# A change to a kernel

A Trainium2 kernel in raw Bass. Each change is traced through the code before it is run; then its result is given, and at the end why.

## The inputs

From the reference program:

~~~python
D_MODEL = 1024
BATCH = 1
SEQ = 256
DEPTH = 1
DEC_BATCH = 8
DEC_SEQ = 1
PAST_LEN = 2048
PAGE_SIZE = 128
N_META = 16
RET_HEADS = 4
RET_DK = 128
RET_DV = 256
RET_QK = RET_HEADS * RET_DK
RET_V = RET_HEADS * RET_DV
CHUNK = 128
LEAD_PAD = (-N_META) % CHUNK
ROPE_BASE = 10000.0
POOL_WINDOWS = (2, 4, 8, 16)
POOL_GROUPS = 4
POOL_GROUP_DIM = D_MODEL // 8
POOL_WIDTH = POOL_GROUPS * POOL_GROUP_DIM
POOL_BUF = max(POOL_WINDOWS) - 1
N_EXPERTS = 32
TOP_K = 4
D_FF = D_MODEL
SWIGLU_LIMIT = 7.0
SWIGLU_ALPHA = 1.702
MOE_BLOCK = 128
EPS = 1e-6
IN_WIDTHS = (RET_QK, RET_QK, RET_V, RET_V, POOL_WIDTH, D_MODEL, D_MODEL)
IN_TOTAL = sum(IN_WIDTHS)
IN_SPLITS = tuple(int(s) for s in np.cumsum(IN_WIDTHS)[:-1])
kernel_name = "gated_retention_pool_moe_step"
_drawn_inputs = setup_inputs
def setup_inputs(seed: int = 0) -> dict:
    key = jax.random.key(seed)
    ks = jax.random.split(key, 24)
    f32 = jnp.float32
    nrm = lambda k, shape, s: jax.random.normal(k, shape, f32) * s
    return {
        "x_prompt": nrm(ks[0], (BATCH, SEQ, D_MODEL), 1.0),
        "x_sample": nrm(ks[1], (DEC_BATCH, DEC_SEQ, D_MODEL), 1.0),
        "state_ret": nrm(ks[2], (DEPTH, DEC_BATCH, RET_HEADS, RET_DK, RET_DV), 0.5),
        "state_pool": nrm(ks[3], (DEPTH, DEC_BATCH, POOL_BUF, POOL_WIDTH), 1.0),
        "meta_tokens": nrm(ks[4], (N_META, D_MODEL), 1.0),
        "norm_mix": 1.0 + nrm(ks[5], (DEPTH, D_MODEL), 0.05),
        "w_in": nrm(ks[6], (DEPTH, D_MODEL, IN_TOTAL), D_MODEL ** -0.5),
        "ret_gn": 1.0 + nrm(ks[7], (DEPTH, RET_V), 0.05),
        "pool_w": nrm(ks[8], (DEPTH, POOL_GROUPS, POOL_GROUP_DIM, POOL_GROUP_DIM), POOL_GROUP_DIM ** -0.5),
        "pool_scale": 1.0 + nrm(ks[9], (DEPTH, POOL_WIDTH), 0.05),
        "w_ret_branch": nrm(ks[10], (DEPTH, RET_V, D_MODEL), RET_V ** -0.5),
        "w_pool_branch": nrm(ks[11], (DEPTH, POOL_WIDTH, D_MODEL), POOL_WIDTH ** -0.5),
        "w_out": nrm(ks[12], (DEPTH, D_MODEL, D_MODEL), D_MODEL ** -0.5),
        "norm_ffn": 1.0 + nrm(ks[13], (DEPTH, D_MODEL), 0.05),
        "w_router": nrm(ks[14], (DEPTH, D_MODEL, N_EXPERTS), D_MODEL ** -0.5),
        "b_router": nrm(ks[15], (DEPTH, N_EXPERTS), 0.01),
        "w_gate_up": nrm(ks[16], (DEPTH, N_EXPERTS, D_MODEL, 2 * D_FF), D_MODEL ** -0.5),
        "b_gate_up": nrm(ks[17], (DEPTH, N_EXPERTS, 2 * D_FF), 0.02),
        "w_down": nrm(ks[18], (DEPTH, N_EXPERTS, D_FF, D_MODEL), D_FF ** -0.5),
        "b_down": nrm(ks[19], (DEPTH, N_EXPERTS, D_MODEL), 0.02),
        "norm_final": 1.0 + nrm(ks[20], (D_MODEL,), 0.05),
    }
def setup_inputs(seed=0):
    import zlib
    import numpy as np
    out = dict(_drawn_inputs(seed))
    spreads = {}
    factors = {'b_gate_up': 5.648, 'b_down': 6.54}
    for name, (base, spread) in spreads.items():
        noise = np.random.default_rng([zlib.crc32(name.encode()), seed]).standard_normal(out[name].shape)
        drawn = base * np.exp(spread * noise) if base else spread * noise
        out[name] = __import__('jax').numpy.asarray(drawn.astype(out[name].dtype))
    for name, factor in factors.items():
        out[name] = (out[name] * factor).astype(out[name].dtype)
    return out
~~~

## The kernel

This version passes the check below. Parts that the changes do not touch are left out, as marked.

~~~python
from contextlib import ExitStack
import numpy as np
import concourse.bass as bass
from concourse import mybir
F32 = mybir.dt.float32
F32R = mybir.dt.float32r
I32 = mybir.dt.int32
U32 = mybir.dt.uint32
ALU = mybir.AluOpType
ACT = mybir.ActivationFunctionType
AX = mybir.AxisListType
P = 128
D = 1024
KD = D // P
NPR, NS, NM = 256, 8, 16
NT = NPR + NS
# ... lines 17 to 21 left out
NE = 32
TOPK = 4
CAP = 64
NPASS = -(-NT // CAP)
NPAIR = NE // 2
# ... lines 27 to 30 left out
UNIT = 2048
SLOT = 2 * UNIT
RING = 6
KC = KD // 2
# ... lines 35 to 44 stand in the diff
N_IN = len(PROJ)
T_POOL, T_YB, T_YA, T_OUT, T_END = 44, 48, 56, 64, 72
AUX_BANKS = {}
AUX_AFTER = {n: [] for n in range(-1, T_END)}
# ... lines 49 to 73 left out
    last = 0
# ... lines 75 to 132 left out
def build(nc, ins, outs):
# ... lines 134 to 136 left out
    with ExitStack() as ctx:
        def sem(name):
            return ctx.enter_context(nc.semaphore(name))
        mixer_only = ExitStack()
        def sb(name, n, dt=F32, where=ctx):
            return where.enter_context(nc.sbuf_tensor(name, [P, n], dt))
# ... lines 143 to 145 left out
        def slot(s):
            return ring[:, s * SLOT:(s + 1) * SLOT]
# ... lines 148 to 169 left out
        ident, ones = const("ident"), const("ones")
        z_T = sb("z_T", KD * NT).rearrange("p (k t) -> p k t", k=KD)
        y_T = z_T
# ... lines 173 to 188 left out
        ffn_pairs = small[:, 128:136]
# ... lines 190 to 230 left out
        x_T = sb("x_T", KD * P).rearrange("p (k j c) -> p k j c", k=KD, j=2)
        act_T = sb("act_T", 2 * KD * CAP).rearrange("p (j k c) -> p j k c", j=2, k=KD)
        h_raw = sb("h_raw", 2 * D).rearrange("p (j f) -> p j f", j=2)
        hg, hu, hs = (sb(n, KD * CAP).rearrange("p (m c) -> p m c", m=KD) for n in ("hg", "hu", "hs"))
        out_hi, out_lo = sb("out_hi", D, F32R), sb("out_lo", D, F32R)
        one_hot, pair_hot, gated = (sb(n, 3 * P).rearrange("p (t j c) -> p t j c", t=3, j=2)
                                    for n in ("one_hot", "pair_hot", "gated"))
        w_final = sb("w_final", D)
# ... lines 239 to 248 stand in the diff
        def y_tok(t):
            return banks((0, 2, 6)[t], 2)
        Y_HALVES = [(n, t) for n in range(2) for t in (2, 0, 1)]
        x_in = [sem(f"x_in{t}") for t in range(3)]
        ident_in, consts_in, rows_in, hist_in, misc_in, final_in = (
            sem(n) for n in ("ident_in", "consts_in", "rows_in", "hist_in", "misc_in", "final_in"))
        wmix_in = [sem(f"wmix_in{s}") for s in range(MIX_SLOTS)]
        state_in = [sem(f"state_in{s}") for s in range(4)]
        state_out = [sem(f"state_out{s}") for s in range(4)]
        expert_in = [sem(f"expert_in{s}") for s in range(RING)]
# ... lines 259 to 276 left out
        dve_step, act_step, pool_step = sem("dve_step"), sem("act_step"), sem("pool_step")
        used, half_done = sem("used"), sem("half_done")
        one_hot_ready, pair_hot_ready, gated_ready, gathered, x_ready = (
            sem(n) for n in ("one_hot_ready", "pair_hot_ready", "gated_ready", "gathered", "x_ready"))
        raw_ready, hidden_turned, hidden_took, silu_ready, act_ready = (
            sem(n) for n in ("raw_ready", "hidden_turned", "hidden_took", "silu_ready", "act_ready"))
        gate_biased, gate_clipped, up_clipped = sem("gate_biased"), sem("gate_clipped"), sem("up_clipped")
        down_half, out_ready, out_split, hot_ready = (sem(n) for n in ("down_half", "out_ready", "out_split", "hot_ready"))
        gates_turned, g_T_ready, g_b_ready, scattered, y_added = (
# ... lines 286 to 291 stand in the diff
        class Steps:
            def __init__(self, eng, s):
                self.eng, self.s, self.n, self.base = eng, s, 0, 0
            def __call__(self, ins):
# ... lines 296 to 301 left out
            if n < T_YB:
                eng.wait_ge(act_took, n + 1)
            else:
                eng.wait_ge(dve_took, n - T_YB + 1)
# ... lines 306 to 337 stand in the diff
            w_in = ins["w_in"].rearrange("l (k p) n -> p (l k) n", p=P)
            w_pb = ins["w_pool_branch"].rearrange("l (k p) n -> p (l k) n", p=P)
            w_ret = ins["w_ret_branch"].rearrange("l (k p) n -> p (l k) n", p=P)
            w_out = ins["w_out"].rearrange("l (k p) n -> p (l k) n", p=P)
            for t in range(2):
                sp.dma_start(tok[:, t, :], x_prompt[0, t * P:(t + 1) * P, :]).then_inc(x_in[t], 16)
            sp.wait_ge(cleared, 2)
            sp.dma_start(tok[0:NS, 2, :], x_sample.rearrange("b s d -> (b s) d")).then_inc(x_in[2], 16)
            sp.dma_start(tok[NS:NS + NM, 2, :], meta).then_inc(x_in[2], 16)
            def mix_chunk(i):
# ... lines 348 to 352 left out
                if kind == "in":
                    cols = PROJ[c] * P
                    src = w_in[:, :, cols:cols + 2 * P]
                    dst = dst.rearrange("p (k n) -> p k n", k=KD)
                elif kind == "pb":
                    src = w_pb[:, :, c * 512:c * 512 + 512]
                    dst = dst.rearrange("p (k n) -> p k n", k=PG)
                else:
                    src = (w_ret if kind == "ret" else w_out)[:, :, c * 256:c * 256 + 256]
# ... lines 362 to 370 left out
            for s in range(4):
                sp.wait_ge(state_out[s], 32)
            sp.wait_ge(stored, 16 * 3)
            for s in range(2, 4):
                load_chunk(sp, HEAD, None, s)
            for i in range(C_PB, len(CHUNKS)):
                mix_chunk(i)
            for s in range(2):
                sp.wait_ge(tile_done, last_tile(len(CHUNKS) - MIX_SLOTS + 2 * s + 1) + 1)
# ... lines 380 to 400 stand in the diff
            sp.wait_ge(y_out, 16 * 3)
            sp.wait_ge(stored, 16 * 3)
            sp.wait_ge(ret_out, 16)
            for s in range(4):
                sp.wait_ge(state_out[s], 32)
        @block.gpsimd
        def _(pool):
# ... lines 408 to 438 left out
            for g, w in enumerate(WINDOWS):
                pool.wait_ge(act_took, P0 + g + 1)
                src, lag = p_ext[:, g], 1
                for i in range(g + 1):
# ... lines 443 to 446 left out
                    src, lag = dst, 2 * lag
# ... lines 448 to 487 left out
        def _(pe):
            mm = pe.matmul
            def aux(a):
# ... lines 491 to 493 left out
                kind, bank = a[0], AUX_BANKS[a][0]
                if kind == "v":
                    j = a[1]
                    pe.wait_ge(act_took, V0 + j + 1)
                    src = v_T[:, j % 2]
# ... lines 499 to 501 left out
                elif kind == "k":
                    j = a[1]
                    pe.wait_ge(roped, j + 1)
                    src = k_T[:, j]
# ... lines 506 to 571 left out
            def add_logits(d):
                pe.wait_ge(dve_took, T_OUT + d - T_YB + 1)
                for t in (0, 2, 1):
                    c0, n = TILES[t]
# ... lines 576 to 666 left out
            mm(psum[:, 2, 0:3 * NE], before, chosen.rearrange("p t e -> p (t e)"), start=True, stop=False)
            mm(psum[:, 2, NE:3 * NE].rearrange("p (t e) -> p t e", t=2), ones, chosen[:, 0:1].broadcast_to([P, 2, NE]),
               start=False, stop=False)
            mm(psum[:, 2, 2 * NE:3 * NE], ones, chosen[:, 1], start=False, stop=True).then_inc(placed, 1)
            keep_busy(3, 1)
            def count_tokens():
# ... lines 673 to 686 stand in the diff
                    x = x_T[:, 2 * k + i, 1 - j]
                    gate, up = (slot(s)[:, i * UNIT + a + n * 512:i * UNIT + a + (n + 1) * 512] for a in (0, D))
                    first, final = k == 0 and i == 0, k == KC - 1 and i == 1
                    mm(psum[0:CAP, 2 * j + n], x, gate, start=first, stop=final)
                    last = mm(psum[CAP:P, 2 * j + n], x, up, start=first, stop=final)
                    if final and n == 0:
# ... lines 693 to 711 stand in the diff
                    if m % 4 == 0:
                        pe.wait_ge(raw_ready, 2 * NE * r + 4 * p + 2 * j + 1 + m // 4)
                    f0 = m // 2 * 2 * P + m % 2
                    last = pe.transpose(psum[:, 6 + m // 4, (m % 4) * P:(m % 4 + 1) * P],
                                        h_raw[:, j, f0:f0 - m % 2 + 2 * P:2], ident)
                last.then_inc(hidden_turned, 1)
            def gather(r, g, half, bank):
                if half == 0:
                    pe.wait_ge(one_hot_ready, GATHERS * r + g + 1)
                for k in range(4 * half, 4 * half + 4):
                    d0 = k // 2 * 2 * P + k % 2
                    for t in range(3):
                        last = mm(psum[:, bank + half, (k % 4) * P:(k % 4 + 1) * P],
                                  normed[:, t, d0:d0 - k % 2 + 2 * P:2],
                                  one_hot[:, t].rearrange("p j c -> p (j c)"), start=t == 0, stop=t == 2)
                last.then_inc(gathered, 1)
# ... lines 728 to 732 left out
            def turn_gated(r, p, bank):
                pe.wait_ge(gated_ready, NPAIR * r + p + 1)
                for t in range(3):
                    last = pe.transpose(psum[:, bank, t * P:(t + 1) * P], gated[:, t].rearrange("p j c -> p (j c)"), ident)
                last.then_inc(gated_turned, 1)
            def scatter(r, s, tiles, bias=False):
                for d in tiles:
                    if d >= 2:
                        pe.wait_ge(y_added, ADDS * r + KD * s + d)
                    o, c = psum[:, 6 + d % 2, 0:NT], slice(d * P, (d + 1) * P)
                    if bias:
                        mm(o, b_dn[0:NE, c], g_b[0:NE, :], start=True, stop=True).then_inc(scattered, 1)
                    else:
                        mm(o, out_hi[:, c], hot_T[:, :], start=True, stop=False)
                        mm(o, out_lo[:, c], hot_T[:, :], start=False, stop=True).then_inc(scattered, 1)
            def turn_y(t):
# ... lines 749 to 759 stand in the diff
            def one_pass(r, known=None):
                if known is None:
                    pe.wait_ge(xn_ready, 3)
                gather(r, 0, 0, 4)
                gather(r, 0, 1, 4)
                if known is None:
# ... lines 766 to 772 stand in the diff
                turn_hidden(r, 0, 0)
                gather(r, 1, 0, 0)
                gather(r, 1, 1, 0)
                pe.wait_ge(g_b_ready, r + 1)
                for c in range(KC, 2 * KC):
                    if c == KC + 1:
# ... lines 779 to 828 stand in the diff
                with pe.Fori(0, NPASS - 1) as past:
                    r = past + 1
# ... lines 831 to 843 stand in the diff
            A = nc.scalar.activation
            act_e.dma_start(consts[:, 0:EARLY], ins["consts"][:, 0:EARLY]).then_inc(ident_in, 16)
            for o, name, n in ((0, "norm_mix", 8), (8, "ret_gn", 8), (16, "pool_scale", 4), (20, "norm_ffn", 8)):
                act_e.dma_start(rows[o:o + n, 0:P], ins[name].rearrange("l (a p) -> (l a) p", p=P)).then_inc(rows_in, 16)
            act_e.wait_ge(cleared, 1)
            step(A(small[:, 1:2], small[:, 0:1], ACT.Sqrt))
            for t in range(3):
                act_e.wait_ge(x_in[t], 32 if t == 2 else 16)
# ... lines 852 to 905 left out
            def exponents():
                act_e.wait_ge(neg_ready, 1)
                for t, (_, n) in enumerate(TILES):
                    A(expd[0:n, t], logits[0:n, t], ACT.Exp, bias=neg_top[0:n, t:t + 1]).then_inc(exp_ready, 1)
                A(sumsq[0:1, 0:1], sumsq[0:1, 0:1], ACT.Silu).then_inc(out_split, 1)
            def take_hidden(r, p, j, last):
                act_e.wait_ge(half_done, NE * r + 2 * p + j + 1)
                nc.scalar.copy(h_raw[:, j, 0:512], psum[:, 2 * j]).then_inc(raw_ready, 1)
                act_e.wait_ge(used, last + 1)
                nc.scalar.copy(h_raw[:, j, 512:D], psum[:, 2 * j + 1]).then_inc(raw_ready, 1)
# ... lines 916 to 930 stand in the diff
            def one_pass(r, known=None):
                if known is None:
# ... lines 933 to 958 stand in the diff
                c = slice(n * 512, (n + 1) * 512)
                act_e.wait_ge(y_full, i + 1)
                A(y_squares[t][0:rows_n, c], y_tok(t)[0:rows_n, c], ACT.Square,
                  accum_out=y_sums[0:rows_n, 3 * n + t:3 * n + t + 1]).then_inc(y_sq, 1)
            act_e.wait_ge(y_summed, 1)
            A(rms, y_sum, ACT.Sqrt, bias=const("eps")[:, 0:1], scale=1.0 / D).then_inc(y_rms, 1)
            act_e.wait_ge(y_rstd, 1)
            A(normed[0:NS, 2], normed[0:NS, 2], ACT.Copy, scale=rstd[0:NS, 2:3]).then_inc(y_s_ready, 1)
# ... lines 967 to 969 left out
        def _(dve):
            V = nc.vector
            step = Steps(dve, dve_step)
            def aux(a):
                i = AUX_AT[a]
                dve.wait_ge(aux_done, i + 1)
                kind, bank = a[0], AUX_BANKS[a][0]
# ... lines 977 to 1149 left out
            def choose_first():
                V.tensor_tensor(one_hot[:, :, 1], iota[:, :, 0], place[:, :, 1:2].broadcast_to([P, 3, CAP]),
                                ALU.is_equal).then_inc(one_hot_ready, 1)
            def take_x(r, g, bank):
                for half in range(2):
                    k = slice(4 * half, 4 * half + 4)
                    dve.wait_ge(gathered, 2 * GATHERS * r + 2 * g + 1 + half)
                    V.tensor_tensor(x_T[:, k].rearrange("p k j c -> p k (j c)"),
# ... lines 1158 to 1163 stand in the diff
                    dve.wait_ge(gathered, 2 * GATHERS * r + 1 + half)
                    V.tensor_tensor(x_T[:, k, 1], psum[:, 4 + half].rearrange("p (k j c) -> p k j c", k=4, j=2)[:, :, 1],
                                    ffn_pairs[:, k].rearrange("p (k c) -> p k c", c=1).broadcast_to([P, 4, CAP]),
                                    ALU.mult).then_inc(x_ready, 1)
            dve.wait_ge(zeroed, 7)
            choose_first()
            for t, (_, n) in enumerate(TILES):
                last = V.tensor_scalar(neg_top[0:n, t:t + 1], top[0:n, t, 0:1], -1.0, None, ALU.mult)
# ... lines 1172 to 1192 left out
            V.tensor_tensor(gates[:, :, :], gates[:, :, :],
                            gate_rec.rearrange("p (t a) -> p t a", a=1).broadcast_to([P, 3, NE]),
                            ALU.mult).then_inc(gates_ready, 1)
            dve.wait_ge(gates_ready, 1)
            V.tensor_scalar(gates_s[:, :, :], gates[:, :, :], 1.0 / ALPHA, None, ALU.mult).then_inc(y_added, 1)
            dve.wait_ge(y_added, 1)
            def bias(e, m0):
                return b_gu[:, bass.ds(e, 1), m0:m0 + KD].rearrange("p a (m c) -> p (a m) c", c=1).broadcast_to(
                    [P, KD, CAP])
# ... lines 1202 to 1216 stand in the diff
                V.tensor_tensor(gated, pair_hot, gates_s[:, :, bass.ds(2 * p, 2)].rearrange(
                    "p t (j c) -> p t j c", c=1).broadcast_to([P, 3, 2, CAP]), ALU.mult).then_inc(gated_ready, 1)
            def before_silu(r, p, j):
                e, n = 2 * p + j, NE * r + 2 * p + j
                turned = banks(6, 2).rearrange("p (m s c) -> p m s c", m=KD, s=2)
                dve.wait_ge(hidden_turned, n + 1)
                V.tensor_tensor(hg, turned[:, :, 0], bias(e, 0), ALU.add).then_inc(gate_biased, 1)
                V.tensor_tensor(hu, turned[:, :, 1], bias(e, KD), ALU.add).then_inc(hidden_took, 1)
                dve.wait_ge(gate_biased, n + 1)
# ... lines 1226 to 1236 stand in the diff
                    V.tensor_tensor(y_T[:, d], y_T[:, d], psum[:, 6 + d % 2, 0:NT], ALU.add).then_inc(y_added, 1)
            def load_passes():
                dve.wait_ge(passes_ready, 1)
                return dve.value_load(passes_i[0:1, 0:1], min_val=1, max_val=NPASS)
            def one_pass(r, known=None):
# ... lines 1242 to 1268 stand in the diff
                with dve.Fori(0, NPASS - 1) as past:
                    r = past + 1
                    with dve.If(passes > r):
                        V.tensor_scalar(place[:, :, :], place[:, :, :], float(CAP), None, ALU.subtract).then_inc(
                            place_ready, 1)
# ... lines 1274 to 1280 stand in the diff
            for i, (n, t) in enumerate(Y_HALVES):
                rows_n = TILES[t][1]
                c = slice(n * 512, (n + 1) * 512)
                dve.wait_ge(y_sq, i + 1)
                if i == 5:
                    V.tensor_tensor(y_sum, y_sums[:, 0:3], y_sums[:, 3:6], ALU.add).then_inc(y_summed, 1)
                V.tensor_tensor(normed[0:rows_n, t, c], y_tok(t)[0:rows_n, c], w_final[0:rows_n, c], ALU.mult).then_inc(
# ... lines 1288 to 1310 left out
~~~

## The check

Each version is built for the chip and then run in the instruction-level simulator with its race detector on. The run must end, and the outputs must be finite and agree with the reference within bounds. A version can fail by a data race, a semaphore race, a deadlock, NaN or inf, wrong values, a read of memory that it has not written, or a refusal by the build. The simulator fills memory that was never written with NaN and refuses most reads of bytes that still belong to an earlier tile.

## Change 1, to the kernel above

~~~diff
--- before.py
+++ after.py
@@ -35,10 +35,10 @@
 HEAD = [(0, "gu", k) for k in range(KC)] + [(1, "gu", k) for k in range(KC)]
 DOWN = [(0, "dn", q) for q in range(KC)]
 BODY = [(0, "gu", k) for k in range(KC)] + DOWN + [(1, "gu", k) for k in range(KC)]
-TAIL = DOWN
-PASS = len(HEAD) + (NPAIR - 1) * len(BODY) + len(TAIL)
+LAST = HEAD + DOWN + [(1, "dn", q) for q in range(KC)]
+PASS = len(HEAD) + (NPAIR - 2) * len(BODY) + len(LAST)
 assert PASS % RING == 0 and len(BODY) % RING == 0
-ADDS = KD * (NPAIR + 1)
+ADDS = KD * (NPAIR - 1)
 GATHERS = NPAIR + 1
 V0, K0, Q0, P0, G0, GA0, GB0 = 0, 8, 12, 16, 20, 28, 36
 PROJ = [*range(8, 16), *range(4, 8), *range(0, 4), *range(24, 28), *range(16, 24), *range(28, 36), *range(36, 44)]
@@ -239,10 +239,13 @@
         b_dn = sb("b_dn", D)
         g_T = sb("g_T", NT)
         g_b = sb("g_b", NT)
-        hot_T = sb("hot_T", NT, F32R)
-        slot_gate = sb("slot_gate", 4)[:, 0:1]
-        out_sq = sb("out_sq", D)
+        hot_T, hot_last = (sb(n, NT, F32R) for n in ("hot_T", "hot_last"))
+        slot_gates = sb("slot_gates", 4)
+        slot_gate, slot_gate_last = (slot_gates[:, i:i + 1] for i in range(2))
+        out_sq = sb("out_sq", D)[:, :]
         y_squares = (h_raw[:, 0], h_raw[:, 1], out_sq)
+        y_rows = y_squares
+        act_last = out_sq.rearrange("p (j k c) -> p j k c", j=2, k=KD)
         psum = ctx.enter_context(nc.psum_tensor("psum", [P, 8, 512], F32))
         def banks(a, n=1):
             return psum[:, a:a + n].rearrange("p b c -> p (b c)")
@@ -286,6 +289,7 @@
             sem(n) for n in ("gates_turned", "g_T_ready", "g_b_ready", "scattered", "y_added"))
         gated_turned = sem("gated_turned")
         bias_in = sem("bias_in")
+        y_whole, y_kept, y_returned, y_restored = (sem(n) for n in ("y_whole", "y_kept", "y_returned", "y_restored"))
         ffn_in, b_gu_in, gates_ready = (sem(n) for n in ("ffn_in", "b_gu_in", "gates_ready"))
         y_full, y_sq, y_summed, y_weighted, y_rms, y_rstd, y_ready, y_s_ready = (
             sem(n) for n in ("y_full", "y_sq", "y_summed", "y_weighted", "y_rms", "y_rstd", "y_ready", "y_s_ready"))
@@ -306,32 +310,44 @@
         TILES = ((0, P), (P, P), (2 * P, NS))
         gu_w = ins["w_gate_up"].rearrange("l e (k p i) f -> (l e) p k (i f)", p=P, i=2)
         dn_w = ins["w_down"].rearrange("l e (k p i) f -> (l e) p k (i f)", p=P, i=2)
-        def chunk_slot(p, c):
-            return (c if p is None else len(HEAD) + c) % RING
-        def chunk_number(r, p, c):
-            if p is None:
+        def chunk_slot(chunks, c):
+            return (c if chunks is HEAD else len(HEAD) + c) % RING
+        def chunk_number(r, chunks, p, c):
+            if chunks is HEAD:
                 return PASS * r + c
             return PASS * r + len(BODY) * (p - 1) + len(HEAD) + c
-        def counts(chunks, p, s):
-            return sum(32 if chunk[1] == "dn" else 16 for c, chunk in enumerate(chunks) if chunk_slot(p, c) == s)
-        def chunk_there(r, p, c):
-            s = chunk_slot(p, c)
-            head, body, tail = counts(HEAD, None, s), counts(BODY, 1, s), counts(TAIL, NPAIR, s)
-            whole = (head + body * (NPAIR - 1) + tail) * r
-            if p is None:
-                return whole + counts(HEAD[:c + 1], None, s)
-            return whole + head + body * (p - 1) + counts(BODY[:c + 1] if p is not NPAIR else TAIL[:c + 1], 1, s)
+        def signals(chunks, c):
+            if chunks is LAST and c == len(LAST) - 1:
+                return 64
+            return 32 if chunks[c][1] == "dn" else 16
+        def counts(chunks, n, s):
+            return sum(signals(chunks, c) for c in range(n) if chunk_slot(chunks, c) == s)
+        def chunk_there(r, chunks, p, c):
+            s = chunk_slot(chunks, c)
+            head, body, final = (counts(chunk, len(chunk), s) for chunk in (HEAD, BODY, LAST))
+            whole = (head + body * (NPAIR - 2) + final) * r
+            if chunks is HEAD:
+                return whole + counts(HEAD, c + 1, s)
+            return whole + head + body * (p - 1) + counts(chunks, c + 1, s)
         def load_chunk(sp, chunks, p, c):
             j, part, k = chunks[c]
-            s = chunk_slot(p, c)
-            e = 2 * (0 if p is None else p) + j
+            s = chunk_slot(chunks, c)
             if part == "gu":
+                e = 2 * (0 if chunks is HEAD else p) + j
                 src = gu_w[bass.ds(e, 1), :, k, :].rearrange("a p f -> p (a f)")
                 sp.dma_start(slot(s), src).then_inc(expert_in[s], 16)
+                return
+            e = 2 * (p - 1 + j)
+            if signals(chunks, c) == 32:
+                for i in range(2):
+                    src = dn_w[bass.ds(e + i, 1), :, k, :].rearrange("a p f -> p (a f)")
+                    sp.dma_start(slot(s)[:, i * UNIT:(i + 1) * UNIT], src).then_inc(expert_in[s], 16)
             else:
-                for i in range(2):
-                    src = dn_w[bass.ds(e - 2 + i, 1), :, k, :].rearrange("a p f -> p (a f)")
-                    sp.dma_start(slot(s)[:, i * UNIT:(i + 1) * UNIT], src).then_inc(expert_in[s], 16)
+                for f in range(2):
+                    for i in range(2):
+                        o = i * UNIT + f * D
+                        src = dn_w[bass.ds(e + i, 1), :, k, f * D:(f + 1) * D].rearrange("a p f -> p (a f)")
+                        sp.dma_start(slot(s)[:, o:o + D], src).then_inc(expert_in[s], 16)
         block = ctx.enter_context(nc.Block())
         @block.sync
         def _(sp):
@@ -380,21 +396,21 @@
                 load_chunk(sp, HEAD, None, 4 + s)
             def stream(r, chunks, p, first=0):
                 for c in range(first, len(chunks)):
-                    sp.wait_ge(used, chunk_number(r, p, c) - RING + 1)
+                    sp.wait_ge(used, chunk_number(r, chunks, p, c) - RING + 1)
                     load_chunk(sp, chunks, p, c)
             stream(0, HEAD, None, RING)
-            with sp.Fori(1, NPAIR) as p:
+            with sp.Fori(1, NPAIR - 1) as p:
                 stream(0, BODY, p)
             sp.wait_ge(passes_ready, 1)
             passes = sp.value_load(passes_i[0:1, 0:1], min_val=1, max_val=NPASS)
-            stream(0, TAIL, NPAIR)
+            stream(0, LAST, NPAIR - 1)
             with sp.If(passes > 1):
                 with sp.Fori(1, NPASS) as r:
                     with sp.If(passes > r):
                         stream(r, HEAD, None)
-                        with sp.Fori(1, NPAIR) as p:
+                        with sp.Fori(1, NPAIR - 1) as p:
                             stream(r, BODY, p)
-                        stream(r, TAIL, NPAIR)
+                        stream(r, LAST, NPAIR - 1)
             for t in range(2):
                 sp.wait_ge(y_ready, t + 1)
                 sp.dma_start(y_prompt[0, t * P:(t + 1) * P, :], normed[:, t, :]).then_inc(y_out, 16)
@@ -673,14 +689,14 @@
                 for t in range(3):
                     last = mm(psum[:, 3, 0:NE], ones, chosen[:, t], start=t == 0, stop=t == 2)
                 last.then_inc(totals_done, 1)
-            def use_gate_up(r, p, c, j, half):
-                k = BODY[c][2] if p is not None else HEAD[c][2]
-                e = 2 * (0 if p is None else p) + j
-                s = chunk_slot(p, c)
+            def use_gate_up(r, chunks, p, c, j, half):
+                k = chunks[c][2]
+                e = 2 * p + j
+                s = chunk_slot(chunks, c)
                 if half == 0:
                     if k % 2 == 0:
                         pe.wait_ge(x_ready, 2 * GATHERS * r + e + 1 + j + k // 2)
-                    pe.wait_ge(expert_in[s], chunk_there(r, p, c))
+                    pe.wait_ge(expert_in[s], chunk_there(r, chunks, p, c))
                 order = [(i, n) for n in range(2) for i in range(2)] if k == KC - 1 else [(i, n) for i in range(2)
                                                                                           for n in range(2)]
                 for i, n in order[2 * half:2 * half + 2]:
@@ -693,19 +709,41 @@
                         last.then_inc(half_done, 1)
                 if half == 1:
                     last.then_inc(used, 1)
-            def use_down(r, p, c):
-                q = BODY[c][2] if p is not NPAIR else TAIL[c][2]
-                s = chunk_slot(p, c)
-                pe.wait_ge(expert_in[s], chunk_there(r, p, c))
+            def down_rows(s, hidden, q, f, n):
+                for j in range(2):
+                    w = slot(s)[:, j * UNIT + f * D + n * 512:j * UNIT + f * D + (n + 1) * 512]
+                    last = mm(psum[j * CAP:(j + 1) * CAP, 4 + n], hidden[:, j, 2 * q + f], w, start=q == 0 and f == 0,
+                              stop=q == KC - 1 and f == 1)
+                if q == KC - 1 and f == 1 and n == 0:
+                    last.then_inc(down_half, 1)
+                return last
+            def use_down(r, chunks, p, c):
+                q = chunks[c][2]
+                s = chunk_slot(chunks, c)
+                pe.wait_ge(expert_in[s], chunk_there(r, chunks, p, c))
                 order = [(f, n) for n in range(2) for f in range(2)] if q == KC - 1 else [(f, n) for f in range(2)
                                                                                           for n in range(2)]
                 for f, n in order:
-                    for j in range(2):
-                        w = slot(s)[:, j * UNIT + f * D + n * 512:j * UNIT + f * D + (n + 1) * 512]
-                        last = mm(psum[j * CAP:(j + 1) * CAP, 4 + n], act_T[:, j, 2 * q + f], w,
-                                  start=q == 0 and f == 0, stop=q == KC - 1 and f == 1)
-                    if q == KC - 1 and f == 1 and n == 0:
-                        last.then_inc(down_half, 1)
+                    last = down_rows(s, act_T, q, f, n)
+                last.then_inc(used, 1)
+            def use_last_down(r, c):
+                p = NPAIR - 1
+                q = LAST[c][2]
+                s = chunk_slot(LAST, c)
+                if q == 0:
+                    pe.wait_ge(expert_in[s], chunk_there(r, LAST, p, c))
+                    for n in range(2):
+                        pe.wait_ge(out_split, 2 * NPAIR * r + 2 * p + n)
+                        for f in range(2):
+                            last = down_rows(s, act_last, q, f, n)
+                else:
+                    for f in range(2):
+                        if q < KC - 1:
+                            pe.wait_ge(expert_in[s], chunk_there(r, LAST, p, c))
+                        else:
+                            pe.wait_ge(expert_in[s], chunk_there(r, LAST, p, c) - 32 * (1 - f))
+                        for n in range(2):
+                            last = down_rows(s, act_last, q, f, n)
                 last.then_inc(used, 1)
             def turn_hidden(r, p, j):
                 for m in range(KD):
@@ -749,11 +787,19 @@
                 c0, n = TILES[t]
                 for d in range(KD):
                     mm(y_tok(t)[0:n, d * P:(d + 1) * P], y_T[:, d, c0:c0 + n], ident, start=d % 4 == 0, stop=False)
-            def top_up(n, t):
+            def top_up(n, t, hot, final):
                 c0, rows_n = TILES[t]
                 o, c = y_tok(t)[0:rows_n, n * 512:(n + 1) * 512], slice(n * 512, (n + 1) * 512)
-                mm(o, hot_T[:, c0:c0 + rows_n], out_hi[:, c], start=False, stop=False)
-                return mm(o, hot_T[:, c0:c0 + rows_n], out_lo[:, c], start=False, stop=True)
+                mm(o, hot[:, c0:c0 + rows_n], out_hi[:, c], start=False, stop=False)
+                return mm(o, hot[:, c0:c0 + rows_n], out_lo[:, c], start=False, stop=final)
+            def y_back(past):
+                pe.wait_ge(y_kept, 3 * past + 3)
+                for d in range(KD):
+                    if d >= 2:
+                        pe.wait_ge(y_restored, KD * past + d - 1)
+                    for t, (c0, n) in enumerate(TILES):
+                        last = pe.transpose(psum[:, 4 + d % 2, c0:c0 + n], y_rows[t][0:n, d * P:(d + 1) * P], ident[0:n, 0:n])
+                    last.then_inc(y_returned, 1)
             def load_passes():
                 pe.wait_ge(passes_ready, 1)
                 return pe.value_load(passes_i[0:1, 0:1], min_val=1, max_val=NPASS)
@@ -766,7 +812,7 @@
                     count_tokens()
                 for c in range(KC):
                     for half in range(2):
-                        use_gate_up(r, None, c, 0, half)
+                        use_gate_up(r, HEAD, 0, c, 0, half)
                     if c == 2:
                         turn_gates(r)
                 pe.wait_ge(y_added, ADDS * r + 1)
@@ -779,50 +825,77 @@
                         pe.wait_ge(bias_in, 16)
                         pe.wait_ge(hidden_took, NE * r + 1)
                     for half in range(2):
-                        use_gate_up(r, None, c, 1, half)
+                        use_gate_up(r, HEAD, 0, c, 1, half)
                         if KC + 1 <= c < KC + 3:
                             d = 4 * (c - KC - 1) + 2 * half
                             scatter(r, 0, (d, d + 1), bias=True)
-                with pe.Fori(1, NPAIR) as p:
+                with pe.Fori(1, NPAIR - 1) as p:
                     for c in range(KC):
                         for half in range(2):
-                            use_gate_up(r, p, c, 0, half)
+                            use_gate_up(r, BODY, p, c, 0, half)
                             if c == 2:
                                 gather(r, p + 1, half, 2)
                         if c == 0:
                             pe.wait_ge(y_added, ADDS * r + KD * p + 1)
                             turn_hidden(r, p - 1, 1)
                     pe.wait_ge(act_ready, NE * r + 2 * p)
-                    use_down(r, p, KC)
+                    use_down(r, BODY, p, KC)
                     turn_hidden(r, p, 0)
-                    use_down(r, p, KC + 1)
-                    use_down(r, p, KC + 2)
+                    use_down(r, BODY, p, KC + 1)
+                    use_down(r, BODY, p, KC + 2)
                     turn_gated(r, p - 1, 0)
-                    use_down(r, p, KC + 3)
+                    use_down(r, BODY, p, KC + 3)
                     pe.wait_ge(hot_ready, NPAIR * r + p)
                     for c in range(2 * KC, 3 * KC):
                         if c == 2 * KC + 1:
                             pe.wait_ge(out_split, 2 * NPAIR * r + 2 * p + 1)
                             pe.wait_ge(hidden_took, NE * r + 2 * p + 1)
                         for half in range(2):
-                            use_gate_up(r, p, c, 1, half)
+                            use_gate_up(r, BODY, p, c, 1, half)
                             if 2 * KC + 1 <= c < 2 * KC + 3:
                                 d = 4 * (c - 2 * KC - 1) + 2 * half
                                 scatter(r, p, (d, d + 1))
                 passes = load_passes() if known is None else known
-                pe.wait_ge(y_added, ADDS * r + KD * NPAIR + 1)
-                turn_hidden(r, NPAIR - 1, 1)
-                turn_y(0)
+                p = NPAIR - 1
+                for c in range(KC):
+                    for half in range(2):
+                        use_gate_up(r, LAST, p, c, 0, half)
+                        if c == 2:
+                            gather(r, p + 1, half, 2)
+                    if c == 0:
+                        pe.wait_ge(y_added, ADDS * r + KD * p + 1)
+                        turn_hidden(r, p - 1, 1)
+                pe.wait_ge(x_ready, 2 * GATHERS * r + 2 * GATHERS)
+                for c in range(KC, 2 * KC):
+                    for half in range(2):
+                        use_gate_up(r, LAST, p, c, 1, half)
+                    if c == KC:
+                        pe.wait_ge(hidden_took, NE * r + 2 * p)
+                        turn_hidden(r, p, 0)
+                        turn_gated(r, p - 1, 4)
+                    if c == KC + 2:
+                        turn_gated(r, p, 5)
+                        turn_y(0)
+                pe.wait_ge(act_ready, NE * r + 2 * p)
+                pe.wait_ge(g_T_ready, NPAIR * r + NPAIR)
+                use_down(r, LAST, p, 2 * KC)
+                pe.wait_ge(hidden_took, NE * r + 2 * p + 1)
+                turn_hidden(r, p, 1)
+                use_down(r, LAST, p, 2 * KC + 1)
+                turn_y(1)
+                use_down(r, LAST, p, 2 * KC + 2)
+                use_down(r, LAST, p, 2 * KC + 3)
                 pe.wait_ge(hidden_took, NE * r + NE)
                 turn_y(2)
                 pe.wait_ge(act_ready, NE * r + NE)
-                use_down(r, NPAIR, 0)
-                turn_gated(r, NPAIR - 1, 2)
-                use_down(r, NPAIR, 1)
+                use_last_down(r, 3 * KC)
+                use_last_down(r, 3 * KC + 1)
+                pe.wait_ge(hot_ready, NPAIR * r + NPAIR - 1)
+                for n, t in Y_HALVES:
+                    top_up(n, t, hot_T, False)
+                use_last_down(r, 3 * KC + 2)
                 pe.wait_ge(hot_ready, NPAIR * r + NPAIR)
-                turn_y(1)
-                use_down(r, NPAIR, 2)
-                use_down(r, NPAIR, 3)
+                use_last_down(r, 3 * KC + 3)
                 return passes
             passes = one_pass(0)
             with pe.If(passes > 1):
@@ -831,13 +904,15 @@
                     with pe.If(passes > r):
                         pe.wait_ge(out_split, 2 * NPAIR * r + 1)
                         for n, t in Y_HALVES:
-                            top_up(n, t)
-                        scatter(past, NPAIR, range(KD))
+                            last = top_up(n, t, hot_last, True)
+                        last.then_inc(y_whole, 1)
+                        y_back(past)
+                        pe.wait_ge(y_restored, KD * r)
                         one_pass(r, passes)
             for n, t in Y_HALVES:
                 if t == 2:
                     pe.wait_ge(out_split, 2 * NPAIR * passes + n)
-                top_up(n, t).then_inc(y_full, 1)
+                top_up(n, t, hot_last, True).then_inc(y_full, 1)
         @block.scalar
         def _(act_e):
             step = Steps(act_e, act_step)
@@ -916,15 +991,15 @@
             def silu(r, p, j):
                 act_e.wait_ge(gate_clipped, NE * r + 2 * p + j + 1)
                 A(hs[:, :, :], hg[:, :, :], ACT.Silu, scale=ALPHA).then_inc(silu_ready, 1)
-            def take_gates(r, p, bank):
+            def take_gates(r, p, bank, gate):
                 act_e.wait_ge(gated_turned, NPAIR * r + p + 1)
-                A(g_T[:, :], psum[:, bank, 0:NT], ACT.Copy, accum_out=slot_gate).then_inc(g_T_ready, 1)
-            def take_down(r, p, last):
+                A(g_T[:, :], psum[:, bank, 0:NT], ACT.Copy, accum_out=gate).then_inc(g_T_ready, 1)
+            def take_down(r, p, last, gate):
                 act_e.wait_ge(down_half, NPAIR * r + p + 1)
                 act_e.wait_ge(g_T_ready, NPAIR * r + p + 1)
-                A(out_hi[:, 0:512], psum[:, 4], ACT.Copy, scale=slot_gate).then_inc(out_ready, 1)
+                A(out_hi[:, 0:512], psum[:, 4], ACT.Copy, scale=gate).then_inc(out_ready, 1)
                 act_e.wait_ge(used, last + 1)
-                A(out_hi[:, 512:D], psum[:, 5], ACT.Copy, scale=slot_gate).then_inc(out_ready, 1)
+                A(out_hi[:, 512:D], psum[:, 5], ACT.Copy, scale=gate).then_inc(out_ready, 1)
             def load_passes():
                 act_e.wait_ge(passes_ready, 1)
                 return act_e.value_load(passes_i[0:1, 0:1], min_val=1, max_val=NPASS)
@@ -933,26 +1008,38 @@
                     exponents()
                 act_e.wait_ge(gates_turned, r + 1)
                 nc.scalar.copy(g_b[0:NE, :], psum[0:NE, 3, 0:NT]).then_inc(g_b_ready, 1)
-                take_hidden(r, 0, 0, chunk_number(r, None, KC - 1))
+                take_hidden(r, 0, 0, chunk_number(r, HEAD, 0, KC - 1))
                 silu(r, 0, 0)
-                take_hidden(r, 0, 1, chunk_number(r, None, 2 * KC - 1))
+                take_hidden(r, 0, 1, chunk_number(r, HEAD, 0, 2 * KC - 1))
                 silu(r, 0, 1)
-                with act_e.Fori(1, NPAIR) as p:
-                    take_hidden(r, p, 0, chunk_number(r, p, KC - 1))
+                with act_e.Fori(1, NPAIR - 1) as p:
+                    take_hidden(r, p, 0, chunk_number(r, BODY, p, KC - 1))
                     silu(r, p, 0)
-                    take_gates(r, p - 1, 0)
-                    take_down(r, p - 1, chunk_number(r, p, 2 * KC - 1))
-                    take_hidden(r, p, 1, chunk_number(r, p, 3 * KC - 1))
+                    take_gates(r, p - 1, 0, slot_gate)
+                    take_down(r, p - 1, chunk_number(r, BODY, p, 2 * KC - 1), slot_gate)
+                    take_hidden(r, p, 1, chunk_number(r, BODY, p, 3 * KC - 1))
                     silu(r, p, 1)
+                p = NPAIR - 1
+                take_hidden(r, p, 0, chunk_number(r, LAST, p, KC - 1))
+                take_gates(r, p - 1, 4, slot_gate)
+                silu(r, p, 0)
+                act_e.wait_ge(hot_ready, NPAIR * r + p)
+                take_gates(r, p, 5, slot_gate_last)
+                take_hidden(r, p, 1, chunk_number(r, LAST, p, 2 * KC - 1))
+                silu(r, p, 1)
                 passes = load_passes() if known is None else known
                 A(small[:, 1:2], small[:, 0:1], ACT.Sqrt)
-                take_gates(r, NPAIR - 1, 2)
-                take_down(r, NPAIR - 1, chunk_number(r, NPAIR, KC - 1))
+                take_down(r, p - 1, chunk_number(r, LAST, p, 3 * KC - 1), slot_gate)
+                take_down(r, p, chunk_number(r, LAST, p, 4 * KC - 1), slot_gate_last)
                 return passes
             passes = one_pass(0)
             with act_e.If(passes > 1):
-                with act_e.Fori(1, NPASS) as r:
+                with act_e.Fori(0, NPASS - 1) as past:
+                    r = past + 1
                     with act_e.If(passes > r):
+                        act_e.wait_ge(y_whole, r)
+                        for t, (_, n) in enumerate(TILES):
+                            nc.scalar.copy(y_rows[t][0:n], y_tok(t)[0:n]).then_inc(y_kept, 1)
                         one_pass(r, passes)
             for i, (n, t) in enumerate(Y_HALVES):
                 rows_n = TILES[t][1]
@@ -1158,6 +1245,13 @@
                                     psum[:, bank + half].rearrange("p (k c) -> p k c", k=4),
                                     ffn_pairs[:, k].rearrange("p (k c) -> p k c", c=1).broadcast_to([P, 4, P]),
                                     ALU.mult).then_inc(x_ready, 1)
+            def take_last_x(r):
+                for half in range(2):
+                    k = slice(4 * half, 4 * half + 4)
+                    dve.wait_ge(gathered, 2 * GATHERS * r + 2 * NPAIR + 1 + half)
+                    V.tensor_tensor(x_T[:, k, 0], psum[:, 2 + half].rearrange("p (k j c) -> p k j c", k=4, j=2)[:, :, 0],
+                                    ffn_pairs[:, k].rearrange("p (k c) -> p k c", c=1).broadcast_to([P, 4, CAP]),
+                                    ALU.mult).then_inc(x_ready, 1)
             def take_first_x(r):
                 for half in range(2):
                     k = slice(4 * half, 4 * half + 4)
@@ -1202,15 +1296,15 @@
             def choose(r, g):
                 dve.wait_ge(gathered, 2 * GATHERS * r + 2 * g)
                 same_place(one_hot, 2 * g).then_inc(one_hot_ready, 1)
-            def take_down(r, p):
+            def take_down(r, p, gate):
                 for n in range(2):
                     c = slice(n * 512, (n + 1) * 512)
                     dve.wait_ge(out_ready, 2 * NPAIR * r + 2 * p + 1 + n)
-                    V.scalar_tensor_tensor(out_lo[:, c], psum[:, 4 + n], slot_gate, out_hi[:, c].bitcast(F32), ALU.mult,
+                    V.scalar_tensor_tensor(out_lo[:, c], psum[:, 4 + n], gate, out_hi[:, c].bitcast(F32), ALU.mult,
                                            ALU.subtract).then_inc(out_split, 1)
-            def take_hot(r, p):
+            def take_hot(r, p, hot):
                 dve.wait_ge(g_T_ready, NPAIR * r + p + 1)
-                V.tensor_scalar(hot_T[:, :], g_T[:, :], 0.0, None, ALU.is_gt).then_inc(hot_ready, 1)
+                V.tensor_scalar(hot[:, :], g_T[:, :], 0.0, None, ALU.is_gt).then_inc(hot_ready, 1)
             def gate_pair(r, p):
                 same_place(pair_hot, 2 * p + 1).then_inc(pair_hot_ready, 1)
                 dve.wait_ge(pair_hot_ready, NPAIR * r + p + 1)
@@ -1226,11 +1320,11 @@
                 V.tensor_scalar(hg, hg, LIMIT, None, ALU.min).then_inc(gate_clipped, 1)
                 dve.wait_ge(hidden_took, n + 1)
                 V.tensor_scalar(hu, hu, LIMIT, -LIMIT, ALU.min, ALU.max).then_inc(up_clipped, 1)
-            def after_silu(r, p, j):
+            def after_silu(r, p, j, hidden):
                 n = NE * r + 2 * p + j
                 dve.wait_ge(up_clipped, n + 1)
                 dve.wait_ge(silu_ready, n + 1)
-                V.scalar_tensor_tensor(act_T[:, j], hu, 1.0, hs, ALU.add, ALU.mult).then_inc(act_ready, 1)
+                V.scalar_tensor_tensor(hidden[:, j], hu, 1.0, hs, ALU.add, ALU.mult).then_inc(act_ready, 1)
             def add_scattered(r, n):
                 for d in range(KD):
                     dve.wait_ge(scattered, ADDS * r + KD * n + d + 1)
@@ -1242,27 +1336,38 @@
                 choose(r, 1)
                 before_silu(r, 0, 0)
                 take_x(r, 1, 0)
-                after_silu(r, 0, 0)
+                after_silu(r, 0, 0, act_T)
                 add_scattered(r, 0)
                 dve.wait_ge(gates_turned, r + 1)
                 V.memset(gates[:, :, :], 0.0).then_inc(gates_ready, 1)
                 before_silu(r, 0, 1)
-                after_silu(r, 0, 1)
-                with dve.Fori(1, NPAIR) as p:
+                after_silu(r, 0, 1, act_T)
+                with dve.Fori(1, NPAIR - 1) as p:
                     choose(r, p + 1)
                     gate_pair(r, p - 1)
                     before_silu(r, p, 0)
                     take_x(r, p + 1, 2)
-                    dve.wait_ge(used, chunk_number(r, p, 2 * KC - 1) + 1)
-                    after_silu(r, p, 0)
-                    take_hot(r, p - 1)
-                    take_down(r, p - 1)
+                    dve.wait_ge(used, chunk_number(r, BODY, p, 2 * KC - 1) + 1)
+                    after_silu(r, p, 0, act_T)
+                    take_hot(r, p - 1, hot_T)
+                    take_down(r, p - 1, slot_gate)
                     add_scattered(r, p)
                     before_silu(r, p, 1)
-                    after_silu(r, p, 1)
-                gate_pair(r, NPAIR - 1)
-                take_hot(r, NPAIR - 1)
-                take_down(r, NPAIR - 1)
+                    after_silu(r, p, 1, act_T)
+                p = NPAIR - 1
+                choose(r, p + 1)
+                gate_pair(r, p - 1)
+                take_last_x(r)
+                before_silu(r, p, 0)
+                after_silu(r, p, 0, act_last)
+                take_hot(r, p - 1, hot_T)
+                dve.wait_ge(gated_turned, NPAIR * r + p)
+                gate_pair(r, p)
+                take_hot(r, p, hot_last)
+                before_silu(r, p, 1)
+                after_silu(r, p, 1, act_last)
+                take_down(r, p - 1, slot_gate)
+                take_down(r, p, slot_gate_last)
                 return load_passes() if known is None else known
             passes = one_pass(0)
             with dve.If(passes > 1):
@@ -1274,7 +1379,9 @@
                         dve.wait_ge(place_ready, r)
                         dve.wait_ge(gathered, 2 * GATHERS * r)
                         choose_first()
-                        add_scattered(past, NPAIR)
+                        for d in range(KD):
+                            dve.wait_ge(y_returned, KD * past + d + 1)
+                            V.tensor_copy(y_T[:, d], psum[:, 4 + d % 2, 0:NT]).then_inc(y_restored, 1)
                         take_first_x(r)
                         one_pass(r, passes)
             dve.wait_ge(final_in, 16)
~~~

### Trace

1. The diff, in order.
- Constants: `TAIL` becomes `LAST` (16 chunks); `PASS` and `ADDS` change.
- Buffers: `hot_last`, `slot_gates`, `act_last` and `y_rows` over `out_sq`/`h_raw`.
- Semaphores: `y_whole, y_kept, y_returned, y_restored`.
- Loading: `chunk_slot`, `chunk_number`, `signals`, `counts`, `chunk_there`, `load_chunk`; the final chunk comes in four DMAs.
- SP: Fori ends at `NPAIR - 1`, then `stream(0, LAST, NPAIR - 1)`.
- PE: `down_rows`, `use_last_down`, `top_up` with `hot` and `final`, `y_back`, a new last pair on banks 0-7.
- ACT: gate columns as parameters, a last pair, copies of y between passes.
- DVE: `take_last_x`, `act_last`, `hot_last`, restoring of `y_T`.

2. Ring arithmetic. `LAST` = 8 + 4 + 4 = 16. `PASS` = 8 + 14·12 + 16 = 192, divisible by 6. For p=15, `chunk_number` of c=0 is 12·14 + 8 = 176 and of c=15 is 191. The slot of c is (8 + c) % 6, which agrees with 176 % 6 = 2. SP waits `used` ≥ number − 5, so the previous occupant has been consumed before a reload. Slots and chunk numbers agree.

3. Are the expert indices right? For c in 8..11, j=0 gives e = 2·14 = 28, so experts 28 and 29; for c in 12..15, j=1 gives e = 30, so 30 and 31. Gate/up gives 30 + j. These match `act_T` (pair 14) and `act_last` (pair 15).

4. `ADDS` = 8·15 = 120: the bias scatter plus p=1..14. With the initial increment, `y_added` reaches 121 in pass 0, and PE waits for 8·15 + 1 = 121 before `turn_hidden(r, p - 1, 1)` and `turn_y(0)`. The count is met with no surplus.

5. Gather of the last x: `take_last_x` writes `x_T[:, k, 0]`, while the expert j=0 reads index 1 − j = 1. Index 0 was last read by j=1 of pair 14, ahead of this gather on PE, and TensorE matmuls complete in order. `pe.wait_ge(x_ready, 2 * GATHERS * r + 2 * GATHERS)` holds j=1's writes to banks 2-3 until DVE has drained them. Closed.

6. Banks 4-5 take `turn_gated(…, 4)` and `(…, 5)`. Was pair 13's down result read? `out_split` is 1 + 2 per pair; at p=14 PE waited 2·14 + 1 = 29, which is pairs 0..13 complete. `pe.wait_ge(g_T_ready, NPAIR * r + NPAIR)` then holds `use_down` until ACT has read both transposes.

7. `use_last_down` at q=0 waits `out_split` 30 for n=0 and 31 for n=1: exactly pair 14's two halves. `top_up(…, hot_T, False)` follows with `hot_ready` 15. ACT overwrites `out_hi` for pair 15 only after `down_half` 16, signalled at q=3, after those top-ups on PE. Closed by that increment.

8. Banks 0-1 under `turn_y(0)`: `turn_hidden(r, p, 0)` waited `raw_ready` for both halves, so ACT has copied out. Banks 2-3 under `turn_y(1)`: the same through `turn_hidden(r, p, 1)`. Banks 6-7 under `turn_y(2)`: `hidden_took` reaches 32. The `start` at d % 4 == 0 comes once per bank and quadrant group, and later top-ups use `start=False`. Accumulation stays whole.

9. Could the engines lock? DVE `take_hot(p − 1)` needs `g_T_ready` 15; ACT gives it after `gated_turned` 15, which PE issues after `turn_hidden(r, p, 0)`, needing only `raw_ready`. Then `hot_ready` 15 frees ACT for gate 16; DVE `gate_pair(r, p)` waits `gated_turned` 15 before overwriting `gated`. PE's `turn_gated(r, p, 5)` follows. Nothing in the chain waits on a later member. `silu` and `act_ready` reach 32 likewise.

10. `act_last`: 2·8·64 = 1024 floats, the width of `out_sq`. DVE writes both halves before `act_ready` 32, which PE awaits. `hot_last` is written whole before `hot_ready` 16. Both slot gates are written by `accum_out` before ACT and DVE read them. No operand is read unwritten.

11. Further passes: `y_whole` orders PE before ACT's copies; `y_kept` 3·past + 3 orders the transposes; `y_restored` d − 1 protects banks 4-5, two alternating; `KD * r` holds the next gather. The final `top_up` waits `out_split` 32 for n=0 and 33 for n=1, as the sums give.

12. The four-part load. For c=15, the slot is (8 + 15) % 6 = 5, and `signals` is 64. SP issues, in order, f=0 i=0, f=0 i=1, f=1 i=0, f=1 i=1, each `.then_inc(expert_in[s], 16)` on the one `expert_in[5]`, with no wait between. Call B the value before them; PE's `chunk_there` is B + 64. Does any other chunk of slot 5 add to B concurrently? The previous occupant is c=9, waited in full by `use_down` before its `used` increment, so B is settled.

13. For q = KC − 1, PE runs `pe.wait_ge(expert_in[s], chunk_there(r, LAST, p, c) - 32 * (1 - f))`. At f=0 that is B + 32, meant to say that both f=0 halves landed; at f=1 it is B + 64. Which increments can make B + 32? Any 32 of the 64: for instance f=0 i=0 with f=1 i=0, or partial completions of all four. The Trainium skill's DMA page says a DMA raises its semaphore from up to 16 independently finishing engines, that completion is not FIFO per issuing engine, and that two DMAs in flight sharing one semaphore let an intermediate threshold pass before the earlier has landed. Its remedy is a semaphore per in-flight buffer.

14. Is there another line that closes this? Between PE's `use_last_down(r, 3 * KC + 2)` and that wait stands only `hot_ready` 16, from DVE, which knows nothing of the DMA. SP waits on nothing between the four starts. So at B + 32 PE's `down_rows(s, act_last, q, 0, n)` reads `slot(s)` columns 0..1023 and 2048..3071 with no proof that their DMAs have landed. All other dn chunks wait for their full 32, so the ambiguity is confined to this wait.

15. Forecast. The bank, count and lock checks close. The intermediate wait on `expert_in[5]` can be met by different DMAs' increments on every pass, independent of the routing, and a detector of ambiguous waits should flag it. The unordered read of the ring slot is the consequence of the same wait, so a semaphore race ranks first and a data race second.

Verdict before the run: it fails with a semaphore race (chance of passing: 8 in 100).

### Result

The version failed with a semaphore race.

~~~text
SemaphoreRace: PE (I-2428) waits for semaphore $126 expert_in5 >= 544, which can be met by SP (I-319) (incremented it to 528), SP (I-320) (incremented it to 544) and also by SP (I-321) (incremented it to 560), SP (I-322) (incremented it to 576): on hardware the wait may pass after either.
~~~

## Trying a fix

Steps 12 to 14 found it. Slot 5 carries `expert_in5` to B = 512 before the final chunk in pass 0, so I-2428 waits for B + 32 = 544. I-319 to I-322 each add 16 of the 64, unordered. The f=1 parts need their own semaphore, leaving exactly 32 for f=0.

~~~diff
--- before.py
+++ after.py
@@ -291,4 +291,5 @@
         bias_in = sem("bias_in")
         y_whole, y_kept, y_returned, y_restored = (sem(n) for n in ("y_whole", "y_kept", "y_returned", "y_restored"))
+        last_half_in = sem("last_half_in")
         ffn_in, b_gu_in, gates_ready = (sem(n) for n in ("ffn_in", "b_gu_in", "gates_ready"))
         y_full, y_sq, y_summed, y_weighted, y_rms, y_rstd, y_ready, y_s_ready = (
@@ -318,6 +319,4 @@
             return PASS * r + len(BODY) * (p - 1) + len(HEAD) + c
         def signals(chunks, c):
-            if chunks is LAST and c == len(LAST) - 1:
-                return 64
             return 32 if chunks[c][1] == "dn" else 16
         def counts(chunks, n, s):
@@ -339,5 +338,5 @@
                 return
             e = 2 * (p - 1 + j)
-            if signals(chunks, c) == 32:
+            if chunks is not LAST or c < len(LAST) - 1:
                 for i in range(2):
                     src = dn_w[bass.ds(e + i, 1), :, k, :].rearrange("a p f -> p (a f)")
@@ -348,5 +347,5 @@
                         o = i * UNIT + f * D
                         src = dn_w[bass.ds(e + i, 1), :, k, f * D:(f + 1) * D].rearrange("a p f -> p (a f)")
-                        sp.dma_start(slot(s)[:, o:o + D], src).then_inc(expert_in[s], 16)
+                        sp.dma_start(slot(s)[:, o:o + D], src).then_inc(expert_in[s] if f == 0 else last_half_in, 16)
         block = ctx.enter_context(nc.Block())
         @block.sync
@@ -739,8 +738,8 @@
                 else:
                     for f in range(2):
-                        if q < KC - 1:
+                        if q < KC - 1 or f == 0:
                             pe.wait_ge(expert_in[s], chunk_there(r, LAST, p, c))
                         else:
-                            pe.wait_ge(expert_in[s], chunk_there(r, LAST, p, c) - 32 * (1 - f))
+                            pe.wait_ge(last_half_in, 32 * r + 32)
                         for n in range(2):
                             last = down_rows(s, act_last, q, f, n)
~~~

At f=0 the wait for 544 now counts all `expert_in5` increments up to there; at f=1 `last_half_in` must reach 32 per pass. The next pass's loads into slot 5 follow `used`, which PE raises after both waits. `signals` gives 32 for every down chunk, so `chunk_there` stays in step over passes. One semaphore is added. The main risk is a fault in the last pair or the restoring of y that this race hid. Chance of passing: 86 in 100.

The patched version passed the check.

The run confirms that the ambiguous wait is gone and that no second fault shows in the simulator; the patched version was not run on a chip. The patch cures the fault: each of the two waits counts every increment that its semaphore can have received by then, since the next one on it comes only after the `used` that PE raises behind the wait. It gives up no overlap, since the f=0 products still need not wait for the f=1 parts. The `32 * r + 32` count is tried only for the passes that the check's inputs take.

## Why change 1 failed

A threshold below the full count of DMAs in flight together on one semaphore does not tell which of them have landed. The message and the Trainium skill's DMA page give this rule. The page also reports stale data read on trn2 when two DMAs in flight share a semaphore, so a chip could read stale weights here. Before the change, `use_down` waited for both DMAs of every down chunk in full, so their order did not matter.

The trace in hindsight. The forecast was right, and steps 12 to 14 decided it. Step 9 has a false side claim. It says `turn_hidden(r, p, 0)` comes "needing only `raw_ready`"; PE also waits `hidden_took` 30 just before it and, earlier, `x_ready` 34. Both come from DVE lines ahead of `take_hot(r, p - 1, hot_T)`, so the no-deadlock conclusion stands. The second fault named, a read of the ring slot before its DMA lands, is the same wait's consequence; the patched version waits in full for each half and does not have it.

To carry over. When a chunk is split into several DMAs so that part of it can be used early, check that no wait for a partial count shares its semaphore with DMAs of the later part that can be in flight before that wait is met.
